# A change to a kernel

A Trainium2 kernel in Tile. Each change is traced through the code before it is run; then its result is given, and at the end why.

## The inputs

From the reference program:

~~~python
D_MODEL = 1024
BATCH = 1
SEQ = 512
DEPTH = 2
HEAD_DIM = 128
N_MEM_TOK = 256
MEM_HEADS = 4
MEM_W = MEM_HEADS * HEAD_DIM
A_GROUPS = ((128, 1), (512, 4), (2048, 16))
N_A_GROUPS = len(A_GROUPS)
A_HEADS = 8
A_W = A_HEADS * HEAD_DIM
B_Q_HEADS = 8
B_KV_HEADS = 2
B_GROUP = B_Q_HEADS // B_KV_HEADS
B_W = B_Q_HEADS * HEAD_DIM
B_KV_W = B_KV_HEADS * HEAD_DIM
MIX_W = A_W
BRANCH_W = MIX_W + MEM_W
IN_A = 3 * N_A_GROUPS * A_W + MEM_W + BRANCH_W
IN_B = B_W + 2 * B_KV_W + MEM_W + BRANCH_W
ROPE_THETA = 500000.0
ROT_DIM_A = HEAD_DIM // 4
AXIAL_THETA = 10000.0
GRID_W = 64
Q_BLOCK = 128
EPS = 1e-6
N_A = (DEPTH + 1) // 2
N_B = DEPTH // 2
kernel_name = 'hybrid_dilated_axial_gqa_encoder'
_drawn_inputs = setup_inputs
def setup_inputs(seed: int = 0) -> dict:
    key = jax.random.key(seed)
    ks = jax.random.split(key, 16)
    nrm = jax.random.normal
    f32 = jnp.float32
    return {
        'x': nrm(ks[0], (BATCH, SEQ, D_MODEL), f32),
        'mem': nrm(ks[1], (BATCH, N_MEM_TOK, D_MODEL), f32),
        'norm_g': 1.0 + 0.01 * nrm(ks[2], (DEPTH, D_MODEL), f32),
        'mem_norm_g': 1.0 + 0.01 * nrm(ks[3], (DEPTH, D_MODEL), f32),
        'w_mem_kv': nrm(ks[4], (DEPTH, D_MODEL, 2 * MEM_W), f32) * D_MODEL ** -0.5,
        'mem_qn_g': 1.0 + 0.01 * nrm(ks[5], (DEPTH, HEAD_DIM), f32),
        'mem_kn_g': 1.0 + 0.01 * nrm(ks[6], (DEPTH, HEAD_DIM), f32),
        'w_out': nrm(ks[7], (DEPTH, BRANCH_W, D_MODEL), f32) * BRANCH_W ** -0.5,
        'w_in_a': nrm(ks[8], (N_A, D_MODEL, IN_A), f32) * D_MODEL ** -0.5,
        'qn_a': 1.0 + 0.01 * nrm(ks[9], (N_A, N_A_GROUPS, HEAD_DIM), f32),
        'kn_a': 1.0 + 0.01 * nrm(ks[10], (N_A, N_A_GROUPS, HEAD_DIM), f32),
        'w_in_b': nrm(ks[11], (N_B, D_MODEL, IN_B), f32) * D_MODEL ** -0.5,
        'qn_b': 1.0 + 0.01 * nrm(ks[12], (N_B, HEAD_DIM), f32),
        'kn_b': 1.0 + 0.01 * nrm(ks[13], (N_B, HEAD_DIM), f32),
    }
def setup_inputs(seed=0):
    import zlib
    import numpy as np
    out = dict(_drawn_inputs(seed))
    spreads = {}
    factors = {'norm_g': 8.0,
     'mem_norm_g': 8.0,
     'mem_qn_g': 8.0,
     'mem_kn_g': 8.0,
     'qn_a': 8.0,
     'kn_a': 8.0,
     'qn_b': 8.0,
     'kn_b': 8.0}
    for name, (base, spread) in spreads.items():
        noise = np.random.default_rng([zlib.crc32(name.encode()), seed]).standard_normal(out[name].shape)
        drawn = base * np.exp(spread * noise) if base else spread * noise
        out[name] = __import__('jax').numpy.asarray(drawn.astype(out[name].dtype))
    for name, factor in factors.items():
        out[name] = (out[name] * factor).astype(out[name].dtype)
    return out
~~~

## The kernel

This version passes the check below. Parts that the changes do not touch are left out, as marked.

~~~python
import math
from contextlib import ExitStack
import numpy as np
import concourse.bass as bass
import concourse.tile as tile
from concourse import mybir
from concourse._compat import with_exitstack
F32 = mybir.dt.float32
F32R = mybir.dt.float32r
AF = mybir.ActivationFunctionType
ALU = mybir.AluOpType
AX = mybir.AxisListType
PSUM = bass.MemoryType.PSUM
DRAM = bass.MemoryType.DRAM
D, S, NM = 1024, 512, 256
EPS = 1e-6
QS = 128 ** -0.5
TCKW = {}
NBIG, NM4, NS2, SCRATCH = 7, 23, 14, 2048
RING, LEAD = 4, 2
BULK, ACTIVE, SET_AT, MEM_B, PREP_Y, PREP_B, HALF, SET_B = 2, 2, 15, 14, 1, 1, {"a": 3, "b": 3, "o": 0}, 12
MEM_STEP = 1, 1
MEM_D = 4
PAUSE = 2
DIRECT, DIRECT_B = (7,), (3, 4, 5, 6, 7)
LO_K, TURN_K, HI_V, LO_V = (4, 4), (8, 6), (1, 6), (9, 2)
PD = 2
EO = 2, 2, 1, 2, 2, 1
# ... lines 29 to 38 stand in the diff
class Driver:
    def __init__(self):
        self.slot = 0
        self.urgent = []
        self.bulk = []
        self.after = []
        self.first = []
        self.banks = []
    def release(self, gen, delay):
        self.banks.append([self.slot + delay, gen])
    def free(self):
        due = [t for t in self.banks if t[0] <= self.slot + 1]
        self.banks = [t for t in self.banks if t[0] > self.slot + 1]
        for _, gen in due:
            try:
                self.urgent.append([self.slot + 1 + max(1, next(gen)), gen])
            except StopIteration:
                pass
    def spawn(self, gen, delay=0):
        self.urgent.append([self.slot + delay, gen])
    def later(self, gen, delay=0):
        self.bulk.append([self.slot + delay, gen])
    def late(self, f):
        self.after.append(f)
    def soon(self, f):
        self.first.append(f)
    def _begin(self):
        first, self.first = self.first, []
        for f in first:
            f()
    def _step(self, q, t):
        try:
            t[0] = self.slot + max(1, next(t[1]))
        except StopIteration:
            q.remove(t)
    def tick(self, bulk=None):
        self.slot += 1
        self._begin()
        for t in list(self.urgent):
            if t[0] <= self.slot:
                self._step(self.urgent, t)
        n = bulk or BULK
        for t in self.bulk[:ACTIVE]:
            if n and t[0] <= self.slot:
                self._step(self.bulk, t)
                n -= 1
        for f in self.after:
            f()
        self.after = []
    def half(self):
        self._begin()
# ... lines 90 to 92 left out
        for f in self.after:
            f()
        self.after = []
# ... lines 96 to 100 left out
def trunk_kernel(ctx: ExitStack, tc: tile.TileContext, x, mem, wall, norm_g, mem_norm_g, gcol,
                 qn_a, kn_a, qn_b, kn_b, ident_d, mask_d, tab_a, tab_b, out):
    nc = tc.nc
    V, A, G, T = nc.vector, nc.scalar, nc.gpsimd, nc.tensor
    pool = ctx.enter_context(tc.tile_pool(name="pool", bufs=1))
    small = ctx.enter_context(tc.tile_pool(name="small", bufs=8))
    psum = ctx.enter_context(tc.tile_pool(name="psum", bufs=4, space=PSUM))
    dram = ctx.enter_context(tc.tile_pool(name="dram", bufs=4, space=DRAM))
    ctx.enter_context(tc.manual_schedule())
    drv = Driver()
# ... lines 111 to 122 left out
    def split(hi, lo, src, act=True):
        if act:
            A.copy(hi, src)
        else:
            V.tensor_copy(hi, src)
        V.tensor_tensor(lo, src, hi.bitcast(F32), ALU.subtract)
# ... lines 129 to 137 left out
    ORDER = ("21", "11", "T1", "T2", "22", "T3", "T4")
    LOADS = (("21", "21"), ("11", "11"), ("T1", "12"), ("T2", "22"), ("22", "22"), ("T3", "12"))
    GROUPS = {"T2": (2, 2), "T2b": (2, 2), "O1": (1, 4)}
    def pieces(kind):
        return 2 * GROUPS[kind][0] if kind in GROUPS else 4 if kind in ("W1", "W1b", "W1bs", "W1o") else 8
    class Weights:
        def __init__(self):
            self.items, self.last, self.need, self.allocs, self.sums = [], [], [], [], []
            self.users, self.kinds = {}, []
            g = 0
            for c in SEQ:
                kind, d = PLAN[c], sum(pieces(k) for k in PLAN[:c])
                base = len(self.items)
                if kind in GROUPS:
                    units, nb = GROUPS[kind]
                    if kind == "O1":
                        n = PLAN[c - 1] == "O1"
                        for x in range(2):
                            self.items.append((c, "P", x))
                            self.last.append(g + 5)
# ... lines 158 to 162 left out
                    for u in range(units):
                        for x in (2 * u, 2 * u + 1):
                            self.items.append((c, "P", x))
                            self.last.append(g + (u + 1) * nb - 1)
# ... lines 167 to 171 left out
                else:
                    n = 1 if kind in ("W1", "W1b", "W1bs", "W1o") else 2
                    at = {k: [d + i * n + x for x in range(n)] for i, k in enumerate(("11", "21", "12", "22") if kind == "W1o" else ("21", "11", "12", "22"))}
                    if kind == "W2c":
                        at = {k: [(d + 4 * (k[1] == "1") + o, w, x) for x in range(n)] for k, o, w in (("21", 0, 3), ("11", 1, 1), ("12", 1, 1), ("22", 0, 3))}
                    self.allocs += [((c, k, x), at[q][x], kind) for k, q in LOADS for x in range(n)]
                    for k in ORDER[:5] + ("T4", "T3") if kind == "W1o" else ORDER:
                        for x in range(n):
                            self.items.append((c, k, x))
                            self.last.append(g)
# ... lines 182 to 184 left out
                            if k != "T4":
                                self.users[c, k, x] = 1 if k in ("22", "T3") or k == "11" and c >= T1_DMA else 2
                            g += 1
                self.kinds += [kind] * (g - len(self.kinds))
            assert sum(pieces(k) for k in PLAN) == wall.shape[0]
# ... lines 190 to 218 left out
        def sum(self, force=False, want=None):
            for n, (key, d) in enumerate(self.sums[:8]):
# ... lines 221 to 225 left out
                if k == "T1" and c >= T1_DMA:
                    if not self.ripe(self.load_at, key, force):
                        continue
                    self.load(G, self.tile[key], d, accum_op=ALU.add)
                elif k == "T1":
                    if not (self.ripe(self.load_at, key, force, 4 if c in KEEP_C else None) and self.ripe(self.at, (c, "11", x), force)):
                        continue
                    V.tensor_tensor(self.tile[key], self.tile[key], self.tile[c, "11", x], ALU.add)
                    self.use((c, "11", x))
                elif k == "T2":
                    if not (self.ripe(self.load_at, key, force) and self.ripe(self.at, (c, "T1", x), force, 1 if c < T1_DMA else None)):
                        continue
                    G.dma_start(self.tile[key], self.tile[c, "T1", x], accum_op=ALU.add)
                    self.use((c, "T1", x))
                elif k == "T3":
                    if not self.ripe(self.load_at, key, force):
                        continue
                    self.load(G, self.tile[key], d, accum_op=ALU.add)
                else:
                    if not (self.ripe(self.lo_at, (c, "21", x), force, 1) and self.ripe(self.at, (c, "T2", x), force, T4_AT.get(c))):
                        continue
                    self.tile[key] = self.tile[c, "21", x]
                    G.dma_start(self.tile[key], self.tile[c, "T2", x], accum_op=ALU.add)
                    self.use((c, "T2", x))
# ... lines 250 to 253 left out
        def hi(self, force=False):
            i = self.n_hi
            if i >= len(self.items) or not self.ripe(self.at, self.items[i], force, 1 if self.items[i][1] == "T1" and self.items[i][0] < T1_DMA else None):
                return False
            if i >= RING and self.last[i - RING] > self.g - (not force and self.items[i - RING][1] != "P"):
# ... lines 259 to 262 left out
            A.copy(wh, self.tile[self.items[i]])
# ... lines 264 to 266 left out
        def lo(self):
# ... lines 268 to 271 left out
            V.tensor_tensor(wo, self.tile[key], wh.bitcast(F32), ALU.subtract)
# ... lines 273 to 284 left out
        def advance(self):
            self.g += 1
            for _ in range(1 if self.kinds[self.g] == "W1bs" else 2):
# ... lines 288 to 296 left out
            assert self.n_lo > self.taken, (self.g, self.taken)
            self.taken += 1
            return self.op[self.taken - 1]
    W = Weights()
    def chunk(units, nb, group, evac):
        ps = [None] * nb
        for u in range(units):
            w = []
            for h, l in (W.take(), W.take()):
                w += [(h[:, k * 512:(k + 1) * 512], l[:, k * 512:(k + 1) * 512]) for k in range(2)]
            for b in range(nb):
                if u == 0:
                    ps[b] = pj()
                group(w, u, b, ps[b])
                drv.free()
                if u == units - 1:
                    drv.release(evac(b, ps[b]), 2)
                W.advance()
                drv.tick()
    n_half = [0]
    PRODUCTS = (("12", 0, True), ("11", 1, True), ("S1", 0, True), ("S2", 1, False), ("S4", 0, False), ("S3", 1, False), ("22", 0, True))
    def s_chunk(n, act, ev, tokens=True, pre=None, half=False, soon=False, tight=False, place=None, pairs=False, K=4, tail=None):
        units, per = n // 256, 1024 // n
        bank, snap = [None, None, None], {}
        def keep(name, u, b):
            t = snap[name, u] = place({"z": "11", "s5": "22", "s2": "12", "s3": "21"}[name], u) if place else s2(name="sn")
            A.copy(t, b)
            yield 1
            if name in ("z", "s5") and tail:
                tail[0](name, u, t)
            if name == "s3":
                diff(u)
                yield 1
                yield from ev("22", u, snap["s5", u])
        def diff(u):
            if (u, "22") not in snap:
                c = snap[u, "22"] = snap["s5", u]
                V.tensor_tensor(c, c, snap["s3", u], ALU.subtract)
        def add(q, name, u, b):
            t = snap[name, u]
            if name == "s3":
                diff(u)
            if tail and q == "11":
                yield from tail[3](u, t, b)
                return
            V.tensor_tensor(t, b, t, ALU.subtract if q == "12" else ALU.add)
            if not tail:
                yield 1
            yield from ev(q, u, t)
        after = ((keep, "z"), (add, "11", "z"), (keep, "s5"), (keep, "s2"), (add, "12", "s2"), (keep, "s3"), (add, "21", "s3"))
        def mid(u, b):
# ... lines 348 to 355 stand in the diff
            if fresh:
                bank[s] = [(at if s == 2 else pj)() for _ in range(units)]
            for x in range(K // per):
                wh, wo = [t.rearrange("p (c k e) -> p k c e", c=2, e=256) if pairs else t.rearrange("p (k c) -> p k c", c=n) for t in W.take()]
                ah, al = act[a][:, 0], act[a][:, 1]
                def regions():
                    for b in range(2):
# ... lines 363 to 369 stand in the diff
                            mm_early(o, ah[:, k, ts], wh[:, k, c], al[:, k, ts], wh[:, k, c], False)
                        for k in range(per):
                            mm_late(o, ah[:, k, ts], wo[:, k, c], k == per - 1)
                        while ("21", 1) not in snap:
                            drv.free()
                            drv.tick()
                        tail[2](b, snap["21", b], snap["s5", b], o, c)
                    continue
                for b, k, kk, bs, o in regions():
                    if half and b and k == per // 2:
                        n_half[0] += 1
                        if n_half[0] % half == 0:
                            drv.half()
                    st = fresh and kk == 0 and (units == 2 or b == 0)
                    if tokens:
                        mm_early(o, ah[:, kk, bs], wh[:, k], al[:, kk, bs], wh[:, k], st)
                    else:
                        mm_early(o, wh[:, k, bs], ah[:, kk], wh[:, k, bs], al[:, kk], st)
                for b, k, kk, bs, o in regions():
                    if tokens:
                        mm_late(o, ah[:, kk, bs], wo[:, k], kk == K - 1)
                    else:
                        mm_late(o, wo[:, k, bs], ah[:, kk], kk == K - 1)
                drv.free()
                W.advance()
                if x == K // per - 1:
                    f, *arg = after[i]
                    for u in range(units):
                        d = 2 if f is keep or tight and i == 1 else 2 + u + (units == 1 and i == 6 and not soon)
                        drv.release(f(*arg, u, bank[s][u]), d)
                drv.tick()
    def rstd_of(ss, n):
        r = sm(n, "rstd")
        e = sm(n, "mse")
        G.tensor_scalar(e, ss, EPS, None, ALU.add)
        G.tensor_tensor(r, e, half[:, 0:n], ALU.pow)
        return r
    ident = pool.tile([128, 128], F32, name="ident")
    gc = pool.tile([128, 10], F32, name="gc")
    gk = pool.tile([128, 3], F32, name="gk")
    tabs = pool.tile([128, 2048], F32, tag="tabs", name="tabs", bufs=1)
    mask = tabs[:, 0:512]
    ropeA = tabs[:, 512:2048].rearrange("p (c b s e) -> p c b s e", c=2, b=4, s=6)
    half = pool.tile([128, 8], F32, name="half")
    rm = pool.tile([128, 6], F32, name="rm")
    ones = tabs[0:1, 0:128]
    V.memset(half, -0.5)
    V.memset(ones, 1.0)
    A.activation(small.tile([128, 1], F32, tag="sm1", name="warm"), half[:, 0:1], AF.Exp)
    class Act:
        def __init__(self, n):
# ... lines 421 to 426 left out
    def norm_1(xb, both=False):
        ss = sm(2, "ss")
        for j in range(2):
            jk = s2(name="sq")
            if both and j:
                V.tensor_tensor_reduce(jk, xb[j], xb[j], 1.0 / 1024.0, 0.0, ALU.mult, ALU.add, ss[:, j:j + 1])
            else:
                A.activation(jk, xb[j], AF.Square, scale=1.0 / 32.0, accum_out=ss[:, j:j + 1])
        r, e = sm(1, "rstd"), sm(1, "mse")
        G.tensor_tensor(e, ss[:, 0:1], ss[:, 1:2], ALU.add)
# ... lines 437 to 440 left out
    def turn4(src, hi, lo, mid=None):
        p = at("xT")
        for k in range(4):
            T.transpose(p[:, k * 128:(k + 1) * 128], src[:, k * 128:(k + 1) * 128], ident)
        p = p.rearrange("p (k t) -> p k t", k=4)
        if mid:
            mid()
# ... lines 448 to 456 left out
    def proj_t(act, sels, evac, mid=None):
        def group(w, u, b, p):
# ... lines 459 to 461 left out
            if mid:
                mid(u, b)
# ... lines 464 to 466 left out
        chunk(2, len(sels), group, evac)
# ... lines 468 to 479 left out
    def first_t(H, top, c):
        ps = [(k, turn4(top[j], *slot(H, k, c))) for k, j in (("12", 1), ("11", 0))]
        for k, p in ps:
            A.copy(whole(k, c), p)
    def diffs_t(H, low, c):
        f22 = whole("22", c)
        A.copy(f22, turn4(low[1], None, None))
# ... lines 487 to 489 left out
        V.tensor_tensor(s1, p, f22, ALU.subtract)
        V.tensor_tensor(s3, full["11", c], p, ALU.subtract)
        split(*slot(H, "S1", c), s1)
    def rest_t(H, c, ds, spread=False):
        def put(k, f):
            hi, lo = slot(H, k, c)
            A.copy(hi, f)
            (drv.soon if spread and c and k == "S2" else drv.late)(lambda: V.tensor_tensor(lo, f, hi.bitcast(F32), ALU.subtract))
        s1, s2_, s4, s3, f22 = [full.pop((k, c)) for k in ("S1", "11", "12", "S3", "22")]
        V.tensor_tensor(s2_, s1, s2_, ALU.subtract)
        if not spread:
            V.tensor_tensor(s4, s4, s2_, ALU.add)
        put("S2", s2_)
        if spread:
            yield ds[0] - 1
            V.tensor_tensor(s4, s4, s2_, ALU.add)
# ... lines 506 to 514 left out
    def head_sq(p, n=4, by=QS):
        ss = sm(n, "hss")
        for j in range(n):
            jk = small.tile([128, 128], F32, tag="junk", name="junk", bufs=2)
            A.activation(jk, p[:, j * 128:(j + 1) * 128], AF.Square, scale=by, accum_out=ss[:, j:j + 1])
# ... lines 520 to 534 left out
    def row_load(name, src):
        t = m4(name="row")
        nc.sync.dma_start(t, src.to_broadcast([128, D]))
# ... lines 538 to 555 left out
    def put_norm(q, gain, hi, lo, wait=0):
        drv.late(lambda: A.activation(hi, q, AF.Copy, scale=gain))
        if wait:
            yield wait
        drv.soon(lambda: V.scalar_tensor_tensor(lo, q, gain, hi.bitcast(F32), ALU.mult, ALU.subtract))
        yield 1
    def mem_kv(layer, M, mid=None):
# ... lines 563 to 565 left out
        def ev_k(b, p):
            r = head_sq(p) if layer else head_sq(p, by=rm[:, 2 + b:3 + b])
            def rest():
# ... lines 569 to 574 left out
                yield from put_norm(q, gk_m[layer], kt_[0][:, :, cs], kt_[1][:, :, cs], LO_K[layer])
            drv.release(rest(), 2)
            yield 1
        def ev_v(b, p):
            t = s2(name="vr") if layer else raw[:, b * 512:b * 512 + 512]
            A.activation(t, p, AF.Copy, scale=0.5 if layer else rm[:, 4 + b:5 + b])
            yield HI_V[layer]
            A.copy(vt_[0][:, b], t)
            yield LO_V[layer]
            V.tensor_tensor(vt_[1][:, b], t, vt_[0][:, b].bitcast(F32), ALU.subtract)
            yield 1
        proj_t(M, NAT[:2], ev_k, mid)
        proj_t(M, NAT[:2], ev_v)
        return kt_, vt_
    def pipeline(n, *stages, ready=None, step=1):
        last = max(k for k, _, _ in stages)
        for t in range(n + last):
            while ready and t < n and not ready(t):
                yield 1
            for k, f, late in stages:
                if 0 <= t - k < n:
                    if late:
                        drv.late(lambda f=f, i=t - k: f(i))
# ... lines 598 to 600 left out
    def mem_attn(qm, km, vm, put, step):
# ... lines 602 to 611 left out
        def exps(i):
            nm, den, rd, pp = pr[i]
            sp = sc.pop(i)
            for j in range(2):
                A.activation(pp[:, j], sp[:, j], AF.Exp, bias=nm[:, j:j + 1], accum_out=den[:, j:j + 1])
        def recip(i):
            V.reciprocal(pr[i][2], pr[i][1])
        def scale(i):
            _, _, rd, pp = pr[i]
            for j in range(2):
                A.activation(pp[:, j], pp[:, j], AF.Copy, scale=rd[:, j:j + 1])
# ... lines 623 to 630 left out
        def hi(i):
            A.copy(pts[i][0], tp[i])
        def lo(i):
            V.tensor_tensor(pts[i][1], tp.pop(i), pts[i][0].bitcast(F32), ALU.subtract)
# ... lines 635 to 644 left out
        def out_(i):
            h, b2 = divmod(i, 2)
            if b2:
                os = put(h)
                A.copy(os, oo.pop(h))
                put(h, os)
        yield from pipeline(8, (0, score, 0), (1, exps, 0), (6, pv, 0), (4, turn, 0), (2, scale, 0),
                            (0, top, 1), (1, recip, 1), (4, hi, 1), (4, lo, 1), (6, out_, 1), step=step)
    def out_rest(ys, acc, done, evac):
        def ev(n, b, p):
            while (n, b) not in done:
                yield 1
            V.tensor_tensor(acc[b][n], p, acc[b][n], ALU.add)
            yield 1
            yield from evac(n, b, acc[b])
        ws = []
        for bs in ((0, 1), (2, 3)):
            for n in range(2):
                if len(ws) == n:
                    ws.append([])
                    for h, l in (W.take(), W.take()):
                        ws[n] += [(h[:, k * 512:(k + 1) * 512], l[:, k * 512:(k + 1) * 512]) for k in range(2)]
                w = ws[n]
                for b in bs:
                    cs = slice(b * 128, (b + 1) * 128)
                    while any(y is None for y in ys):
                        drv.tick()
                    p = pj()
                    for k in range(4):
                        mm_early(p, ys[k][0][:, cs], w[k][0], ys[k][0][:, cs], w[k][1], k == 0)
                    for k in range(4):
                        mm_late(p, ys[k][1][:, cs], w[k][0], k == 3)
                    drv.free()
                    drv.release(ev(n, b, p), 2)
                    W.advance()
                    drv.tick()
    def gates(od, o_done, o_here, direct, forms=False):
        ys, yf, y_done, YW = [None] * 4, [None, None], set(), {}
        def gate(H, first, g, half=False):
# ... lines 684 to 686 left out
            def ev(q, u, t):
# ... lines 688 to 691 left out
                def load():
                    if "o" not in got and all(h in o_done for h in hs):
                        o = got["o"] = s2(name="og")
                        nc.sync.dma_start(o.rearrange("p (h t) -> p h t", h=2), od[h0:h0 + 2, :, ts].rearrange("h p t -> p h t"))
                        got[h0] = got[h0 + 1] = o.rearrange("p (h t) -> p h t", h=2)
                    for n, h in enumerate(hs):
                        if h in got:
                            continue
                        if h in o_here:
                            got[h] = o_here[h][:, None, ts].to_broadcast([128, 2, 256])
                        elif h in o_done and (hs[1 - n] in direct):
                            o = s2(name="og")[:, 0:256]
                            nc.sync.dma_start(o, od[h, :, ts])
# ... lines 705 to 714 left out
                A.activation(th, t, AF.Tanh, scale=0.5)
                yield 1
                V.scalar_tensor_tensor(t, th, 1.0, t, ALU.add, ALU.mult)
                yield 1
                if not all(h in got for h in hs):
# ... lines 720 to 723 left out
                    if not all(h in o_here for h in hs):
                        yield 1
                if g < 2:
                    times(yf[g][j][:, i * 512:(i + 1) * 512])
                    y_done.add((g, i, j))
# ... lines 729 to 731 left out
                if forms:
                    ys[2 * j + i] = t
                    return
                A.copy(yt[j][0][:, :, ts], tv)
                yield 1
                V.tensor_tensor(yt[j][1][:, :, ts], tv, yt[j][0][:, :, ts].bitcast(F32), ALU.subtract)
                y_done.add((g, i, j))
                if {(2, 0, j), (2, 1, j)} <= y_done:
                    for k in range(2):
                        ys[2 * j + k] = (yt[j][0][:, k], yt[j][1][:, k])
            s_chunk(256, H, ev, tokens=False, half=half, soon=g == 2)
        def prep_y():
            def wait(*gi):
                while not {(g, i, j) for g, i in gi for j in range(2)} <= y_done:
                    yield 1
            def put(k, src):
                t = big(F32R, "y" + k)
                for j in range(2):
                    js = slice(j * 512, (j + 1) * 512)
                    lo = t[:, 1024 + j * 512:1024 + (j + 1) * 512]
                    A.copy(t[:, js], src[j])
                    V.tensor_tensor(lo, src[j], t[:, js].bitcast(F32), ALU.subtract)
                YW[k] = t.rearrange("p (a k t) -> p a k t", a=2, k=4)
            while None in yf:
                yield 1
            a11, a21, a12, a22 = [[yf[g][j][:, i * 512:(i + 1) * 512] for j in range(2)] for g in range(2) for i in range(2)]
            yield from wait((1, 0))
            put("12", a12)
            yield 1
            yield from wait((0, 0))
            put("11", a11)
            yield 1
            yield from wait((0, 1), (1, 1))
            s1 = [s2(name="ys") for _ in range(2)]
            for j in range(2):
                V.tensor_tensor(s1[j], a21[j], a22[j], ALU.subtract)
            yield 1
            put("S1", s1)
            yield 1
            for j in range(2):
                V.tensor_tensor(s1[j], s1[j], a11[j], ALU.subtract)
            yield 1
            put("S2", s1)
            yield 2
            for j in range(2):
                V.tensor_tensor(a12[j], a12[j], s1[j], ALU.add)
            yield 1
            put("S4", a12)
            yield 1
            for j in range(2):
                V.tensor_tensor(a21[j], a11[j], a21[j], ALU.subtract)
            yield 1
            put("S3", a21)
            yield 2
            put("22", a22)
        YL = {}
        def prep_l():
            def put(k, src):
                t = m4(F32R, "yl" + k)
                drv.late(lambda: A.copy(t[:, 0:512], src))
                drv.soon(lambda: V.tensor_tensor(t[:, 512:1024], src, t[:, 0:512].bitcast(F32), ALU.subtract))
                YL[k] = t.rearrange("p (a k t) -> p a k t", a=2, k=2)
            while ys[2] is None:
                yield 1
            put("12", ys[2])
            yield 1
            while ys[0] is None:
                yield 1
            put("11", ys[0])
            yield 1
            while ys[1] is None or ys[3] is None:
                yield 1
            a11, a21, a12, a22 = ys
            s1, s2_ = s2(name="yl"), s2(name="yl")
            V.tensor_tensor(s1, a21, a22, ALU.subtract)
            put("S1", s1)
            yield 1
            V.tensor_tensor(s2_, s1, a11, ALU.subtract)
            put("S2", s2_)
            yield 1
            V.tensor_tensor(a12, a12, s2_, ALU.add)
            put("S4", a12)
            yield 1
            put("22", a22)
            yield 1
            V.tensor_tensor(a21, a11, a21, ALU.subtract)
            put("S3", a21)
        return gate, prep_y, YW, (prep_l, YL) if forms else ys
    def out_proj(YW, ys, src, evac, tiles, half=False, last=None):
        acc, done = {}, set()
        def place(q, u):
            i = int(q[0]) - 1
            if 2 * i not in acc:
                for v, t in enumerate(tiles()):
                    acc[2 * i + v] = halves(t)
            return acc[2 * i + u][int(q[1]) - 1]
        def ev(q, u, t):
            b, n = 2 * (int(q[0]) - 1) + u, int(q[1]) - 1
# ... lines 830 to 842 stand in the diff
                yield 1
            V.tensor_tensor(acc[b][n], t, acc[b][n], ALU.add)
            yield from evac(n, b, acc[b])
        def sum_11(u, z, p):
            t = s2(name="sn")
            A.copy(t, p)
# ... lines 849 to 855 stand in the diff
            if name == "z":
                G.dma_start(acc[b][n], t, accum_op=ALU.add)
            else:
                V.tensor_tensor(t, t, acc[b][n], ALU.add)
        def sum_21(u, t, p):
            assert (0, 2 + u) in done
            V.tensor_tensor(t, p, acc[2 + u][0], ALU.add)
        def final(u, t, t22, p, c):
            V.tensor_tensor(t[:, c], p, t[:, c], ALU.add)
# ... lines 865 to 871 stand in the diff
    mt = [m4(name="m") for _ in range(2)]
    nc.scalar.dma_start(ident, ident_d)
    row0 = m4(name="row0")[0:1, :]
    nc.sync.dma_start(row0, mem_norm_g[0:1, :])
    nc.sync.dma_start(mt[0][:, 0:512], mem[0:128, 0:512])
    W.dma(2)
    nc.sync.dma_start(mt[1], mem[128:256])
    nc.sync.dma_start(mt[0][:, 512:1024], mem[0:128, 512:1024])
    W.dma(2)
    row_load("x", norm_g[0:1, :])
    W.dma(2)
    tabA = s2(name="tabA")[:, 0:256].rearrange("p (b c d) -> p b c d", b=2, c=4)
    grA = s2(name="grA")[:, 0:192].rearrange("p (s c) -> p s c", s=6)
    nc.sync.dma_start(gc, gcol)
    for c in range(4):
        nc.sync.dma_start(xt[c], xv[c])
        if c % 2 and c < 3:
            W.dma(2)
    H, H2 = {}, {}
    xb = [halves(t) for t in xt]
    def prep():
        n = {}
        for c in range(5):
            if c < 4:
                n[c] = norm_1(xb[c], c == 2)
            if c:
                norm_2(xb[c - 1], n[c - 1], rows["x"])
            if 1 < c < 4:
                first_t(H, xb[c - 2], c - 2)
            yield 1
        def forms(c):
            yield from diffs_t(H, xb[2 + c], c)
            yield 3
            yield from rest_t(H, c, (2, 2, 2))
        drv.spawn(forms(1), 1)
        yield from forms(0)
    def setup():
        nc.sync.dma_start(mask, mask_d)
        nc.sync.dma_start(tabA, tab_a.rearrange("p (b c d) -> p b c d", b=2, c=4))
        nc.sync.dma_start(grA[:, 0:3], qn_a[0:1, :, 0:32].to_broadcast([128, 3, 32]))
        nc.sync.dma_start(grA[:, 3:6], kn_a[0:1, :, 0:32].to_broadcast([128, 3, 32]))
        yield 4
        V.tensor_tensor(gk, gc[:, 0:3], gc[:, 3:6], ALU.mult)
        V.tensor_scalar(gk, gk, QS, None, ALU.mult)
        V.tensor_scalar(gc[:, 6:8], gc[:, 6:8], QS, None, ALU.mult)
        V.memset(gk[0:32, :], 1.0)
        V.tensor_scalar(grA[:, 0:3], grA[:, 0:3], QS, None, ALU.mult)
        yield 6
        for cs_ in range(2):
            V.tensor_tensor(ropeA[:, cs_], tabA[:, cs_, :, None, :].to_broadcast([128, 4, 6, 32]),
                            grA[:, None].to_broadcast([128, 4, 6, 32]), ALU.mult)
# ... lines 923 to 935 left out
    def square(b, j):
        A.activation(s2(name="sq"), mb[b][j], AF.Square, scale=1.0 / 32.0, accum_out=ss[b][:, j:j + 1])
    def factor(b):
        e = sm(1, "mse")
        G.tensor_tensor(e, ss[b][:, 0:1], ss[b][:, 1:2], ALU.add)
# ... lines 941 to 970 left out
    drv.spawn(prep(), PD)
    drv.spawn(setup(), SET_AT)
# ... lines 973 to 979 left out
    s_chunk(512, H, ev_v0, tight=True)
    od = dram.tile([12, 128, S], F32, name="od", bufs=1)
    o_done, o_here = set(), {}
    def put_od(i, t=None):
        if t is None:
            return s2(name="o")
        if i in DIRECT:
            o_here[i] = t
            return
        nc.sync.dma_start(od[i], t)
        o_done.add(i)
    qm = [[m4(F32R, "qm").rearrange("p (h t) -> p h t", h=2) for _ in range(2)] for _ in range(2)]
    seen = [0]
    def ev_qm(q, u, t):
# ... lines 994 to 1003 left out
        yield from put_norm(p, gq_m[0], hi, lo)
        seen[0] += 1
    s_chunk(256, H, ev_qm)
    def mem_a():
        while seen[0] < 4:
            yield 1
        yield from mem_attn(qm, km, vm, lambda h, t=None: put_od(8 + h, t), MEM_STEP[0])
    drv.later(mem_a())
    def head_chunk(h):
# ... lines 1013 to 1017 left out
        def ev(q, u, t):
# ... lines 1019 to 1022 left out
            if j:
                A.copy(v12[:, b], t[:, 256:512].rearrange("p (a e) -> p a e", a=2))
# ... lines 1025 to 1031 left out
            V.tensor_tensor(xn[:, 0:n, 0:16], ta[:, 0:n, 0:16], tb_[:, 0:n, 16:32], ALU.subtract)
            V.tensor_tensor(xn[:, 0:n, 16:32], ta[:, 0:n, 16:32], tb_[:, 0:n, 0:16], ALU.add)
# ... lines 1034 to 1036 left out
            def put():
                if j:
                    A.activation(ks[:, 0, cs], p[:, 0], AF.Copy, scale=gk[:, 1:2])
                    V.tensor_scalar(ks[:, 1, cs], p[:, 1], gk[:, 2:3], None, ALU.mult)
                else:
                    A.copy(qs[:, :, cs], p[:, 1:3])
                    A.copy(qk0[:, 0].rearrange("p (a c) -> p c a", c=4)[:, b], p[:, 0])
                    V.tensor_scalar(qk0[:, 1].rearrange("p (a c) -> p c a", c=4)[:, b], p[:, 3], gk[:, 0:1], None, ALU.mult)
                n_done[0] += 1
            drv.late(put)
        s_chunk(512, H, ev)
        return qk0, qs, ks, v12, n_done
    MB = 3.0e38
    def attn_a(h, qk0, qs, ks, v12, n_done):
# ... lines 1051 to 1055 left out
        def exps():
            for o, b, c0, c1 in todo:
                A.activation(prob[o][:, b, c0:c1], prob[o][:, b, c0:c1], AF.Exp, bias=st[:, o, 0, b:b + 1],
# ... lines 1059 to 1062 left out
        for o in range(2):
            new = []
            for b2 in range(2):
# ... lines 1066 to 1081 left out
                def top(mine=mine, sp=sp):
                    for i, (o, b, c0, c1) in enumerate(mine):
                        V.tensor_tensor_reduce(prob[o][:, b, c0:c1], sp[:, i, c0:c1], mask[:, o * 256 + c0:o * 256 + c1],
                                               -1.0, MB, ALU.add, ALU.min, st[:, o, 0, b:b + 1])
                drv.late(top)
# ... lines 1087 to 1118 left out
        V.tensor_tensor(d[:, 0], nm, own[:, :, 0], ALU.subtract)
        V.tensor_tensor(d[:, 1], nm, oth_[:, :, 0], ALU.subtract)
        e = small.tile([128, 2, 8], F32, tag="e", name="e", bufs=2)
        drv.soon(lambda: A.activation(e, d, AF.Exp))
# ... lines 1123 to 1128 left out
        V.tensor_tensor(dn, w[:, 0], w[:, 1], ALU.add)
# ... lines 1130 to 1138 left out
        def scale(o):
            for b in range(4):
                c0, c1 = (64 if o == 0 and b == 0 else 0), (192 if o == 0 and b == 3 else 256)
                pb = prob[o][:, b, c0:c1]
                if h == 7:
                    A.activation(pb, pb, AF.Copy, scale=c[:, o, b:b + 1])
                else:
                    V.tensor_scalar(pb, pb, c[:, o, b:b + 1], 0.5, ALU.mult, ALU.mult)
        def turn(o):
            if o:
                parts = [[(b, k) for b in range(4)] for k in range(2)]
                pts[o] = m4(name="pT").rearrange("p (k t) -> p k t", k=2)
            else:
                parts = [[(0, 0), (3, 1), (0, 1), (1, 0)], [(1, 1), (2, 0), (2, 1), (3, 0)]]
                pts[o] = [m4(F32R, "pT") for _ in range(2)]
            for i, part in enumerate(parts):
                pt = at("pt")
                for n, (b, k) in enumerate(part):
                    T.transpose(pt[:, n * 128:(n + 1) * 128], prob[o][:, b, k * 128:(k + 1) * 128], ident)
                def copy(pt=pt, i=i):
                    if o:
                        (V.tensor_copy if i else A.copy)(pts[o][:, i], pt)
                    else:
                        js = slice(i * 512, (i + 1) * 512)
                        split(pts[0][0][:, js], pts[0][1][:, js], pt)
                drv.late(copy)
        def split_v0():
            v = [s2(F32R, "v0").rearrange("p (b e) -> p b e", b=4) for _ in range(2)]
            split(v[0], v[1], v0)
            return v
        def pv(o):
            oo = at("oo")
            if o:
                for b in range(4):
                    cs = slice(b * 128, (b + 1) * 128)
                    for k in range(2):
                        T.matmul(oo[:, cs], v12[:, b, k], pts[o][:, k, cs], start=(k == 0), stop=(k == 1), skip_group_check=True)
            else:
                vh, vl = v0s
                for m in range(4):
                    ms = slice(m * 256, (m + 1) * 256)
                    q = oo[:, (m - 1) * 128:(m + 1) * 128] if m else oo.rearrange("p (b t) -> p b t", b=4)[:, 0:4:3]
                    mm3(q, vh[:, m], vl[:, m], pts[0][0][:, ms], pts[0][1][:, ms], m == 0, m == 3)
            def comb():
                if o:
                    A.copy(rs, oo)
                else:
                    V.tensor_tensor(rs.rearrange("p (b a) -> p b a", b=4), oo.rearrange("p (a b) -> p b a", b=4),
                                    rs.rearrange("p (b a) -> p b a", b=4), ALU.add)
            drv.late(comb)
        scale(1)
        yield Y[6]
        scale(0)
        turn(1)
        yield Y[7] + (h == 7)
        turn(0)
        v0s = split_v0()
        yield Y[8]
        pv(1)
        yield Y[9]
# ... lines 1199 to 1205 stand in the diff
        else:
            if c == "b":
                drv.spawn(prep_y(), PREP_Y)
            gate(H, *{"m": (8, 0), "a": (0, 1), "b": (4, 2)}[c])
    x1d = dram.tile([4, 128, D], F32, name="x1d", bufs=1)
    row_load("x1", norm_g[1:2, :])
    def ev_o(n, b, x1):
        if n:
            for j in range(2):
                nc.sync.dma_start(x1d[b][:, j * 512:(j + 1) * 512], x1[j])
            r = norm_1(x1)
            yield EO[0]
            norm_2(x1, r, rows["x1"])
            yield EO[1]
            if b < 2:
                first_t(H2, x1, b)
            else:
                yield from diffs_t(H2, x1, b - 2)
                yield EO[2]
                yield from rest_t(H2, b - 2, (EO[3] + b - 2, *EO[4:]), True)
    drv.spawn(mem_norm(1), MEM_B)
    out_proj(YW, ys, xv, ev_o, lambda: [m4(name="acc") for _ in range(2)])
    ropeB = pool.tile([128, 2048], F32, tag="tabs", name="tabs", bufs=1).rearrange("p (a c b e) -> p a c b e", a=2, c=2, b=4)
    def setup_b():
        tb_raw = s2(name="tbraw").rearrange("p (c b e) -> p c b e", c=2, b=4)
        nc.sync.dma_start(tb_raw, tab_b.rearrange("p (c b e) -> p c b e", c=2, b=4))
        grB = s2(name="grB")[:, 0:256].rearrange("p (a e) -> p a e", a=2)
        nc.sync.dma_start(grB[:, 0], qn_b.to_broadcast([128, 128]))
        nc.sync.dma_start(grB[:, 1], kn_b.to_broadcast([128, 128]))
        yield 4
        for qk in (1, 0):
            if not qk:
                V.tensor_scalar(grB[:, 0], grB[:, 0], QS, None, ALU.mult)
            for cs_ in range(2):
                V.tensor_tensor(ropeB[:, qk, cs_].rearrange("p b (h e) -> p b h e", h=2),
                                tb_raw[:, cs_, :, None, :].to_broadcast([128, 4, 2, 64]),
                                grB[:, qk].rearrange("p (h e) -> p h e", h=2)[:, None].to_broadcast([128, 4, 2, 64]), ALU.mult)
                yield 1
    drv.spawn(setup_b(), SET_B)
    od_b = dram.tile([12, 128, S], F32, name="odb", bufs=1)
    o_done_b, o_here_b = set(), {}
    def put_ob(i, t=None):
        if t is None:
            return s2(name="o")
        if i in DIRECT_B:
            o_here_b[i] = t
            return
        nc.sync.dma_start(od_b[i], t)
        o_done_b.add(i)
    def turn_h(t):
# ... lines 1256 to 1263 left out
    def ev_qmb(q, u, t):
# ... lines 1265 to 1271 left out
        yield from put_norm(p, gq_m[1], hi, lo)
        seen_b[0] += 1
    s_chunk(256, H2, ev_qmb)
    def mem_b():
        while seen_b[0] < 4:
            yield 1
        yield from mem_attn(qm_b, km, vm, lambda h, t=None: put_ob(8 + h, t), MEM_STEP[1])
    drv.later(mem_b())
    def rope_b(t, qk, tab, d):
# ... lines 1281 to 1288 left out
        V.tensor_tensor(x[:, :, 0:64], ta[:, :, 0:64], sb[:, :, 64:128], ALU.subtract)
        V.tensor_tensor(x[:, :, 64:128], ta[:, :, 64:128], sb[:, :, 0:64], ALU.add)
        yield d[2]
    def ev_rot(t, qk, tab, hi, lo, d):
# ... lines 1293 to 1296 left out
        yield from rope_b(t, qk, tab, d)
        p = turn_h(t) if tab[1] > 1 else transpose4(t.rearrange("p (a e) -> p a e", e=128), n)[:, 0:n]
        drv.late(lambda: A.copy(hi, p))
        drv.soon(lambda: V.tensor_tensor(lo, p, hi.bitcast(F32), ALU.subtract))
# ... lines 1301 to 1305 left out
    def ev_qkv(q, u, t):
# ... lines 1307 to 1309 left out
        if j:
            hi, lo = [v[:, b] for v in vb]
            A.activation(hi, t[:, 256:512], AF.Copy, scale=0.5)
            yield from ev_rot(t[:, 0:256], 1, (b, 1), *[v[:, :, cs] for v in kbT], YB["k"])
            V.scalar_tensor_tensor(lo, t[:, 256:512], 0.5, hi.bitcast(F32), ALU.mult, ALU.subtract)
            k_done[b] = drv.slot
        else:
            cs = slice(u * 128, (u + 1) * 128)
            yield from ev_rot(t, 0, (b, 1), *[v[i][:, :, cs] for v in qs_b[0]], YB[0])
            q_done.update((0, b, j) for j in range(2))
    def attn_b():
# ... lines 1321 to 1330 left out
        def exps(i):
            nm, den, rd, pp = pr[i]
            A.activation(pp, sc.pop(i), AF.Exp, bias=nm, accum_out=den)
        def recip(i):
            V.reciprocal(pr[i][2], pr[i][1])
        def scale(i):
            _, _, rd, pp = pr[i]
            A.activation(pp, pp, AF.Copy, scale=rd)
# ... lines 1339 to 1346 left out
        def hi(i):
            b2, j = divmod(i, 2)
            A.copy(pts[b2][0][:, :, j * 128:(j + 1) * 128], tp[i])
        def lo(i):
            b2, j = divmod(i, 2)
            qs = slice(j * 128, (j + 1) * 128)
            V.tensor_tensor(pts[b2][1][:, :, qs], tp.pop(i), pts[b2][0][:, :, qs].bitcast(F32), ALU.subtract)
# ... lines 1354 to 1363 left out
        def out_(i):
# ... lines 1365 to 1367 left out
            if b % 2:
                A.copy(rs[h][:, (b - 1) * 128:(b + 1) * 128], oo.pop(i))
            if b == 3:
                put_ob(h, rs[h])
        yield from pipeline(32, (0, score, 0), (1, exps, 0), (4, pv, 0), (3, turn, 0), (2, scale, 0),
# ... lines 1373 to 1375 left out
    s_chunk(512, H2, ev_qkv, pairs=True)
    qs_b.append([[m4(F32R, "qb").rearrange("p (h t) -> p h t", h=4) for _ in range(2)] for _ in range(2)])
    def ev_q(q, u, t):
        i, j = int(q[0]) - 1, int(q[1]) - 1
        yield from ev_rot(t, 0, (2 * i, 2), *[v[i][:, 2 * j:2 * j + 2] for v in qs_b[1]], YB[1])
        q_done.update((1, 2 * i + n, j) for n in range(2))
    s_chunk(256, H2, ev_q)
    gate, prep_y, YW, ys = gates(od_b, o_done_b, o_here_b, DIRECT_B, True)
    gate(H2, 8, 0, HALF.get("m"))
    gate(H2, 0, 1, HALF.get("a"))
    drv.spawn(prep_y(), PREP_B)
    gate(H2, 4, 2, HALF.get("b"))
# ... lines 1388 to 1391 left out
    def acc_b():
        t = big(name="acc")
# ... lines 1394 to 1396 left out
    out_proj(YW, ys, x1d, ev_o2, acc_b, HALF.get("o"), last_o2)
# ... lines 1398 to 1405 left out
def _weights(w_in_a, w_in_b, w_mem_kv, w_out):
# ... lines 1407 to 1418 left out
    for c in A_ORDER:
        if c.isdigit():
# ... lines 1421 to 1465 left out
def kernel(**inputs):
    import concourse.bacc as _bacc
    from concourse.bass_utils import run_bass_kernel_spmd as _run
# ... lines 1469 to 1479 left out
~~~

## The check

Each version is built for the chip and then run in the instruction-level simulator with its race detector on. The run must end, and the outputs must be finite and agree with the reference within bounds. A version can fail by a data race, a semaphore race, a deadlock, NaN or inf, wrong values, a read of memory that it has not written, or a refusal by the build. The simulator fills memory that was never written with NaN and refuses most reads of bytes that still belong to an earlier tile. Tile gives a tile its slot at its first write; tiles of one tag take their slots in the order in which the code first writes them, while other ready work may be reordered; a deadlock over slots is found when the kernel is built. The race detector takes semaphore waits and drains, with what follows from them, as order. Queue order serves between TensorE's matmuls and transposes, except in the row-tile case below; on another engine it does not order a compute instruction's write after an earlier compute instruction's read, whatever the distance. It also counts as data races, when nothing orders them, two engines on one PSUM bank and 32-partition quadrant, reads included; two matmuls from different row tiles of one tiling mode into one bank and quadrant; and two Pool instructions in which different Q7 cores both read or both write the same 16 partitions, the cores being counted from each operand's start partition. A wait on an engine's compute instruction covers its earlier compute instructions. Most reads of SBUF or PSUM bytes last written under another tensor's name are refused, padding included.

## Change 1, to the kernel above

~~~diff
--- before.py
+++ after.py
@@ -29,10 +29,10 @@
 YB = {"m": (2, 2), "k": (1, 1, 1), 0: (1, 2, 1), 1: (1, 2, 1)}
 Y = [3, 2, 2, 2, 3, 2, 2, 1, 1, 1]
 A_ORDER = "01234567mab"
-PLAN = ["W2"] + ["T2"] * 2 + ["W1", "W2s"] + ["W2" if c.isdigit() else "W1" for c in A_ORDER[1:]] + ["W2"] + ["O1"] * 2 + ["T2b"] * 2 + ["W1bs", "W2c"] + ["W1b"] * 4 + ["W2b", "W1o"]
+PLAN = ["W2"] + ["T2"] * 2 + ["W1", "W2s"] + ["W2" if c.isdigit() else "W1" for c in A_ORDER[1:]] + ["W2", "W1o"] + ["T2b"] * 2 + ["W1bs", "W2c"] + ["W1b"] * 4 + ["W2b", "W1o"]
 SEQ = [1, 2, 0] + list(range(3, len(PLAN)))
 T4_AT = {4: 4}
-T1_DMA = 17
+T1_DMA = 16
 SUM_AT = {"T1": 7, "T3": 10}
 KEEP_C = {0: 14, 3: 14, 4: 12}
 KEEP = {"T2": 8, "T2b": 6, "O1": 6, "W1": 9, "W2": 10, "W2s": 9, "W1bs": 9, "W2c": 9, "W1b": 7, "W2b": 9, "W1o": 7}
@@ -348,8 +348,14 @@
             t = snap["21", u] = s2(name="sn")
             tail[1](u, t, b)
             yield 1
+        def fin(u, b):
+            t, c = snap["21", u], snap["s5", u]
+            V.tensor_tensor(t, b, t, ALU.add)
+            V.tensor_tensor(c, c, b, ALU.subtract)
+            yield 1
+            yield from tail[4](u, t, c)
         if tail:
-            after = after[:5] + ((mid,),)
+            after = after[:5] + ((mid,), (fin,))
         for i, (a, s, fresh) in enumerate(PRODUCTS[:5] + (("22", 2, True), ("S3", 1, False)) if tail else PRODUCTS):
             while a not in act:
                 drv.tick()
@@ -363,7 +369,7 @@
                         o = bank[s][b] if units == 2 else bank[s][0][:, b * 256:(b + 1) * 256]
                         for k in range(per):
                             yield b, k, x * per + k, slice(b * 128, (b + 1) * 128), o
-                if tail and i == 6:
+                if tail and tail[2] and i == 6:
                     for b, c in ((0, slice(0, 512)), (1, slice(0, 512))):
                         o, ts = bank[s][b][:, c], slice(b * 128, (b + 1) * 128)
                         for k in range(per):
@@ -830,13 +836,9 @@
             G.dma_start(t, src[b][:, n * 512:(n + 1) * 512], accum_op=ALU.add)
             yield 2
             done.add((n, b))
-        if last:
-            prep_l, YL = ys
-            drv.spawn(prep_l())
+        prep_l, YL = ys
+        drv.spawn(prep_l())
         s_chunk(512, YW, ev, half=half, tight=True, place=place)
-        if not last:
-            out_rest(ys, acc, done, evac)
-            return
         def ev_l(q, u, t):
             b, n = 2 * (int(q[0]) - 1) + u, int(q[1]) - 1
             while (n, b) not in done:
@@ -849,7 +851,8 @@
             yield 1
             G.dma_start(acc[u][0], t, accum_op=ALU.add)
             yield 1
-            yield from evac(0, u, acc[u])
+            if last:
+                yield from evac(0, u, acc[u])
         def sum_kept(name, u, t):
             b, n = (u, 0) if name == "z" else (2 + u, 1)
             assert (n, b) in done
@@ -865,7 +868,7 @@
             last(0, 2 + u, t, c)
             V.tensor_tensor(t22[:, c], t22[:, c], p, ALU.subtract)
             last(1, 2 + u, t22, c)
-        s_chunk(512, YL, ev_l, tight=True, K=2, tail=(sum_kept, sum_21, final, sum_11))
+        s_chunk(512, YL, ev_l, tight=True, K=2, tail=(sum_kept, sum_21, last and final, sum_11, lambda u, *o: evac(1, 2 + u, o)))
     xv = x.rearrange("(p c) d -> c p d", c=4)
     xt = [m4(name="x") for _ in range(4)]
     rows = {}
@@ -1199,7 +1202,7 @@
         pv(0)
         yield 2
         put_od(h, rs)
-    gate, prep_y, YW, ys = gates(od, o_done, o_here, DIRECT)
+    gate, prep_y, YW, ys = gates(od, o_done, o_here, DIRECT, True)
     for c in A_ORDER:
         if c.isdigit():
             drv.later(attn_a(int(c), *head_chunk(int(c))))
~~~

### Trace

1. Hunks in order.
 - `PLAN`: two `"O1"` entries become one `"W1o"`. `T1_DMA` goes 17 to 16.
 - `s_chunk`: a new generator `fin` reads PSUM bank 1 and writes `snap["21", u]` and `snap["s5", u]` (tag of `s2`). `after` gains a seventh entry.
 - The special branch at `i == 6` now also needs `tail[2]`.
 - `out_proj`: `prep_l` is always spawned and `out_rest` is no longer called.
 - `sum_11`: `evac(0, ...)` runs only with `last`.
 - The tail call gains `last and final` and a fifth function that calls `evac(1, 2 + u, o)`.
 - The first layer's `gates` now has `forms=True`, so `ys[2 * j + i] = t` and seven `m4` tiles `yl...` replace the `yt` tiles.

2. Does the weight count still fit? `GROUPS["O1"]` is (1, 4), so an O1 has 2 pieces and two have 4. `"W1o"` has 4 by `pieces`. The assertion `sum(pieces(k) for k in PLAN) == wall.shape[0]` keeps the same total, and every later `d` is unchanged.

3. Is the content right for W1o? In `out_rest`, O1 number n gives pieces with k = 0, 1 and then k = 2, 3, columns n. The order is therefore (rows 1, col 1), (rows 2, col 1), (rows 1, col 2), (rows 2, col 2). W1o's table is `("11", "21", "12", "22")` with one piece each, the same order, and `"p (k c) -> p k c"` with c=512 is the slicing O1 used. How `_weights` fills those rows is left out, but its total and order need no change.

4. Signs, since sums only add: T1 = B12+B11, T2 = B22+T1, T3 = B12+B22, T4 = B21+T2, with S1 = a21-a22, S2 = S1-a11, S4 = a12+S2, S3 = a11-a21. With raw weights, bank 1 after S2 is a11·B11 + S2·T2; adding S3·T3 gives p. `mid` holds a22·T4 plus the residual, and `fin` adds p for row 2, column 1. `c = s5 - p` is the (2,2) result, as `final` computes. The arithmetic is that of the second layer's tail.

5. Indices of `PLAN`. Old: W2 at 15, O1 at 16 and 17, T2b at 18 and 19, W1bs at 20. New: W1o at 16, T2b at 17 and 18, W1bs at 19. With `T1_DMA` = 16, W1o takes the DMA sum, as the later W1o does, and everything from 19 on still does. Keys of `T4_AT` and `KEEP_C` are at most 4, so none shifts.

6. Is `ys` of the right form? `a11, a21, a12, a22 = ys` needs ys[1] to be token half 2 of head pair 0; `ys[2 * j + i]` with j=0, i=1 is that. `put` stores [128, 512] as `(a k t)` with k=2 and t=256, which fits K=2 and `bs` slices of 128 tokens.

7. Timing of the tail. K=2 and per=2 give one tick per product; let product i run at slot s+i.
 - `mid(0)`: released at s+5 with delay 2, run by `drv.free()` in slot s+6. `mid(1)`: s+7.
 - `fin(0)`: released at s+6 with delay 2, run in slot s+7. `fin(1)`: s+8.
 So `snap["21", u]` exists before `fin(u)` reads it. In `fin`, `b` is the only PSUM input of each Vector instruction, and the write is float32 to SBUF: legal.

8. Could the bank 1 tiles be refilled first? The next chunk takes two `pj()` tiles. If `pj` rotates over four, these are the old bank 0 pair, whose last reader, the "12" add, is emitted at s+5 and s+6. `fin` is emitted before the following chunk asks for bank 1's tiles. The number of `pj` tiles is in a left-out line.

9. The assertions on `done`: entries come from the first `s_chunk`, whose `ev` is the same function for both layers with the same yields. The second layer already runs this pair of chunks and meets them. Any late `ys` only inserts ticks, which helps.

10. Is `acc[u][0]` complete when row tile u is normed? `sum_kept` for "z" and `sum_11` each issue an accumulating DMA into it. `sum_11` begins at s+2 and issues its DMA at about s+4. The "12" path runs at s+5 for u=0, adds into `acc[u][1]`, then calls `ev_o(1, u, acc[u])`. The DMAs are earlier in code, so Tile's tracking puts the norm after both. Dropping `evac(0, ...)` loses nothing, because `ev_o` acts only `if n`.

11. Row tiles 2 and 3: `o` is the pair (t, c). `ev_o` uses `x1[j]` for the store to `x1d`, then `norm_1`, `norm_2` and `diffs_t`, which index a pair like `halves` does. Every byte of t is written by `mid`, and every byte of c by `keep`.

12. Does H2 come in time? Old: b=0 transposed near s+9, b=1 near s+10, and b=2 began `ev_o` at s+9. New: b=0 near s+10, b=1 near s+11, b=2 still at s+9. The output chunk has 7 ticks instead of 8, so the mem chunk starts at s+7 and, after its 8 ticks, `s_chunk(256, H2, ev_qmb)` at s+15 instead of s+16. "12" and "11" are in place by s+11. S1, wanted at s+17, is made from s+13 and s+14. S2 and S4 follow through `rest_t`, with one slot less slack. `while a not in act` guards a form that does not yet exist, but the lines that register a form's second half and the end of `rest_t` are left out. No printed line shows a read before the write.

13. `mem_norm(1)` is spawned at `MEM_B` = 14 and must fill M for s+7 instead of s+8. Its yields are left out, so this slack cannot be counted.

14. `at` tiles: bank 2 is held from s+5 to s+7. `first_t` comes only at s+10 and later. Attention has ended, since `prep_l` needs all four `ys`. Only the mem norm's transposes may lie between.

15. Slots of `s2` (14): ys 4, prep_l 2, then z, s5, s2, "21" and `sum_11` in pairs. The ys go by the time the later ones appear, and t and c (four) stay until s+14, beside square junk, the tiles of `whole` and others. That likely fits. For `m4` (23): acc 4, up to seven yl in place of the `yt` tiles, six raw weight tiles instead of four, the x1 row and the mem tiles. The full total cannot be formed. A closed wait would need a release behind the waiting write; yl tiles are released by products, and the output chunk's raw weights by their splits into `wh` and `wo` and by the sums, all earlier in code than the mem chunk.

16. Weighing. Layout, signs, indices and order all close. What remains open is one slot less slack for H2 and M, and `m4` pressure, either of which could show as a read of unwritten memory or a deadlock. The riskiest new access is `fin` reading `snap["21", u]`; it is closed by `drv.release(f(*arg, u, bank[s][u]), d)`, which runs `mid` first. The forecast is a pass.

Verdict before the run: it passes the check (chance of passing: 64 in 100).

### Result

The version read memory that it had not written, or went out of bounds.

~~~text
RuntimeError: Attempt to read data for sbuf tensor yl12_7545 (id: 1527) accessed memory that's potentially conflicting with
  - pT_7308 (line 114, id: 1493)
~~~

## Trying a fix

The message says that a read through `yl12_7545` met bytes last written as `pT_7308`. Both are `m4` tiles, so yl12 reuses a slot and part of it was still unwritten. In `prep_l`, `put` queues the hi copy with `drv.late`, which runs at the end of that tick. It queues the residual with `drv.soon`, which runs only at the start of the next tick, yet `YL[k]` is set at once. If that tick is the last before the product, `while a not in act` lets it go, and `mm_early` reads `al`, columns 512:1024, before their write is emitted. Spawning `prep_l` in the first layer exposed this; there `ys` likely comes late, where `out_rest` used to wait. A form must be registered after both halves. Doing so in `put` guards all seven forms without delaying their writes.

~~~diff
--- before.py
+++ after.py
@@ -795,7 +795,9 @@
             def put(k, src):
                 t = m4(F32R, "yl" + k)
+                def low():
+                    V.tensor_tensor(t[:, 512:1024], src, t[:, 0:512].bitcast(F32), ALU.subtract)
+                    YL[k] = t.rearrange("p (a k t) -> p a k t", a=2, k=2)
                 drv.late(lambda: A.copy(t[:, 0:512], src))
-                drv.soon(lambda: V.tensor_tensor(t[:, 512:1024], src, t[:, 0:512].bitcast(F32), ALU.subtract))
-                YL[k] = t.rearrange("p (a k t) -> p a k t", a=2, k=2)
+                drv.soon(low)
             while ys[2] is None:
                 yield 1
~~~

With the patch `while a not in act` ticks until `low` has run, so neither half of any `yl` tile can be read before its write. The second layer should be unchanged, since its forms already had to be complete. The first may gain a tick before a product; forms follow one per tick, so the wait should not grow. Hidden risks remain: the shorter slack for the second layer's H2 forms and the mem norm, and values or slot pressure not yet reached by the simulator. Chance of passing: 72 in 100.

The patched version passed the check.

The pass, which was not on a chip, bears out that an incomplete form had been read; which tick it was stays unshown. The patch cures this: `low` writes the second half, then sets the key, and both writes stay deferred. "A form must be registered after both halves" is stricter than the rule: both halves need only be emitted before the first read, and setting the key last is one way to ensure that. "runs only at the start of the next tick" is too narrow, since `half` also calls `self._begin()`. That `ys` comes late is a guess at left-out lines.

## Why change 1 failed

The deciding rule is the check's: most reads of bytes still belonging to an earlier tile are refused, and this matmul's read of `al` is one of them. The order of events comes from the code: the guard tests a key, not a write. Before the change the first layer took `ys` from `yt`, whose entries were set after both writes had been emitted. On a chip the matmul would multiply `pT`'s bytes as the low part of a12 and give wrong values (not run).

The trace in hindsight. Step 9 went wrong: "Any late `ys` only inserts ticks, which helps." A late `ys` can make `put` and the first product meet with no `_begin` between them, which is the failing case. Step 6 looked at `put` for shape only and never asked when `t[:, 512:1024]` is emitted relative to `YL[k]`. Step 12 met the same guard, `while a not in act`, for H2 but did not apply it to `YL`, whose registering lines are printed.

The removed call's `while any(y is None for y in ys): drv.tick()` warned that first-layer `ys` may be late. The second layer of the passing kernel uses the same `put`; likely `ys[2]` was ready earlier there.

Step 16 named a read of unwritten memory as possible, but of H2 or M. The riskiest access was not `fin`'s.

Step 8 was also false, though it did not cause this failure: the patched version leaves those lines as they are and passes. `PRODUCTS` marks "S1" `True`, so the tail chunk takes three pairs of `pj()` tiles. If `pj` rotates over four, the next two tiles are then bank 1's pair, not bank 0's. `chunk` also calls `pj()` and `group` before the `drv.free()` that would run `fin(0)` in slot s+7, so `fin` is not emitted first in that case.

To carry over. When a change sends a second caller through a form builder that registers its tile before a deferred write, walk the case in which the consumer is already waiting on the registration, and check that every half is emitted before the consumer's first read; setting the key after the last half is one way to ensure it.
